# A change to a kernel

A Trainium2 kernel in Tile. Each change is traced through the code before it is run; then its result is given, and at the end why.

## The inputs

From the reference program:

~~~python
D_MODEL = 1024
BATCH = 1
SEQ = 256
DEPTH = 1
D_MIX = D_MODEL
D_POOL = D_MIX // 2
D_ATTN = D_MIX - D_POOL
POOL_WINDOWS = (2, 4, 8, 16)
N_POOL_GROUPS = len(POOL_WINDOWS)
POOL_GROUP_DIM = D_POOL // N_POOL_GROUPS
HEAD_DIM = 64
N_HEADS = D_ATTN // HEAD_DIM
DILATION_PAIRS = ((128, 1), (512, 4), (2048, 16))
Q_BLOCK = 128
D_PROJ_IN = D_POOL + 3 * D_ATTN
D_FF = 2816
N_MOD = 9
EPS = 1e-6
kernel_name = "hybrid_pool_dilated_attn_macaron_block"
_drawn_inputs = setup_inputs
def setup_inputs(seed: int = 0) -> dict:
    key = jax.random.key(seed)
    ks = jax.random.split(key, 20)
    f32 = jnp.float32
    L, D = DEPTH, D_MODEL
    def nrm(k, shape, fan_in, mult=1.0):
        return jax.random.normal(k, shape, f32) * (mult * fan_in ** -0.5)
    def gain(k, shape):
        return 1.0 + 0.05 * jax.random.normal(k, shape, f32)
    return {
        "x": jax.random.normal(ks[0], (BATCH, SEQ, D), f32),
        "c": jax.random.normal(ks[1], (BATCH, D), f32),
        "w_ada": nrm(ks[2], (L, D, N_MOD * D), D, 0.5),
        "b_ada": 0.02 * jax.random.normal(ks[3], (L, N_MOD * D), f32),
        "g_ffn1": gain(ks[4], (L, D)),
        "w1_gate": nrm(ks[5], (L, D, D_FF), D),
        "w1_up": nrm(ks[6], (L, D, D_FF), D),
        "w1_down": nrm(ks[7], (L, D_FF, D), D_FF),
        "g_mix": gain(ks[8], (L, D)),
        "w_in": nrm(ks[9], (L, D, D_PROJ_IN), D),
        "w_pool": nrm(ks[10], (L, N_POOL_GROUPS, POOL_GROUP_DIM, POOL_GROUP_DIM), POOL_GROUP_DIM),
        "pool_scale": gain(ks[11], (L, D_POOL)),
        "w_out": nrm(ks[12], (L, D_MIX, D), D_MIX),
        "g_ffn2": gain(ks[13], (L, D)),
        "w2_gate": nrm(ks[14], (L, D, D_FF), D),
        "w2_up": nrm(ks[15], (L, D, D_FF), D),
        "w2_down": nrm(ks[16], (L, D_FF, D), D_FF),
        "g_final": gain(ks[17], (D,)),
    }
def setup_inputs(seed=0):
    import zlib
    import numpy as np
    out = dict(_drawn_inputs(seed))
    spreads = {}
    factors = {'b_ada': 2.884, 'g_ffn1': 7.643, 'g_mix': 5.079, 'pool_scale': 5.448, 'g_ffn2': 7.552}
    for name, (base, spread) in spreads.items():
        noise = np.random.default_rng([zlib.crc32(name.encode()), seed]).standard_normal(out[name].shape)
        drawn = base * np.exp(spread * noise) if base else spread * noise
        out[name] = jnp.asarray(drawn.astype(out[name].dtype))
    for name, factor in factors.items():
        out[name] = (out[name] * factor).astype(out[name].dtype)
    return out
~~~

## The kernel

This version passes the check below.

~~~python
from contextlib import ExitStack
import numpy as np
import concourse.bass as bass
import concourse.tile as tile
from concourse import mybir
from concourse.bass import ts
from concourse.masks import make_identity
from concourse._compat import with_exitstack
F32 = mybir.dt.float32
F32R = mybir.dt.float32r
AF = mybir.ActivationFunctionType
ALU = mybir.AluOpType
AX = mybir.AxisListType
P = 128
S = 256
NT = S // P
D = 1024
KD = D // P
DFF = 2816
NCH = DFF // 256
NMOD = 9
HEADS = 8
DH = 64
WINDOWS = (2, 4, 8, 16)
EPS = 1e-6
SH1, SC1, GT1, SH2, SC2, GT2, SH3, SC3, GT3 = range(NMOD)
LEAD = 4
HOLD = 4
AHEAD = 5
URGENT = 400
TURN = 2
T2 = 3
WOUT = (2, 0, 1, 3)
ADA = -100
RAW = 4
PARTS = 11
def plan():
    def pairs(m):
        return [("ada", (m * KD + 2 * i, m * KD + 2 * i + 1)) for i in range(KD // 2)]
    def both(sc, sh):
        return [("ada", (sc * KD + j, sh * KD + j)) for j in range(KD)]
    def ffn(f, first):
        units = []
        for ci in range(first, NCH):
            units += [("gu", (f, ci, 0)), ("gu", (f, ci, 1))]
            if 0 < ci < NCH - HOLD + 1:
                units.append(("down", (f, ci - 1)))
        return units + [("down", (f, ci)) for ci in range(NCH - HOLD, NCH)]
    def weave(main, extra, start, stop):
        out, done = [], 0
        for i, u in enumerate(main):
            out.append(u)
            upto = min(max(i + 1 - start, 0), stop - start) * len(extra) // (stop - start)
            out += extra[done:upto]
            done = max(done, upto)
        return out
    order = []
    lead, third = both(SC1, SH1), both(SC3, SH3)
    for j in range(KD):
        order += [lead[j], ("lead", (0, j))]
    f1 = ffn(0, LEAD)
    f1 = f1[:2] + [("down", (0, ci)) for ci in range(LEAD - 1)] + f1[2:]
    order += weave(f1, pairs(GT1) + both(SC2, SH2) + pairs(GT2), 2, len(f1) - 4)
    mix = [("win", (ci, h)) for ci in (1, 2, 3, 0) for h in range(2)] + [("wout", i) for i in WOUT]
    order += weave(mix, third, 4, 10)
    f2 = ffn(1, 0)
    order += weave(f2, pairs(GT3), 8, len(f2) - 8)
    return order
def pack(inp):
    def f(name):
        return np.asarray(inp[name])
    adaT = f("w_ada")[0].T.reshape(NMOD * KD, P, D)
    gu, down = [], []
    for i in (1, 2):
        g = f(f"w{i}_gate")[0].reshape(KD, P, NCH, 256)
        u = f(f"w{i}_up")[0].reshape(KD, P, NCH, 256)
        gu.append(np.stack([g, u], axis=3))
        down.append(f(f"w{i}_down")[0].reshape(NCH, 2, P, D))
    win = f("w_in")[0].reshape(2, 4, P, 4, 512)
    wout = f("w_out")[0].reshape(4, 2, P, D)
    order = plan()
    w = np.empty((len(order), P, 2048), np.float32)
    for i, (kind, a) in enumerate(order):
        if kind == "ada":
            w[i].reshape(P, 2, D)[:] = adaT[list(a)].transpose(1, 0, 2)
        elif kind == "lead":
            w[i].reshape(P, LEAD, 2, 256)[:] = gu[a[0]][a[1], :, :LEAD]
        elif kind == "gu":
            w[i].reshape(P, 4, 2, 256)[:] = gu[a[0]][4 * a[2]:4 * a[2] + 4, :, a[1]].transpose(1, 0, 2, 3)
        elif kind == "down":
            w[i].reshape(P, 2, D)[:] = down[a[0]][a[1]].transpose(1, 0, 2)
        elif kind == "win":
            w[i].reshape(P, 4, 512)[:] = win[a[1], :, :, a[0]].transpose(1, 0, 2)
        else:
            w[i].reshape(P, 2, D)[:] = wout[a].transpose(1, 0, 2)
    vec = np.concatenate([
        f("b_ada")[0].reshape(NMOD * KD, P).T,
        f("g_ffn1")[0].reshape(KD, P).T,
        f("g_mix")[0].reshape(KD, P).T,
        f("g_ffn2")[0].reshape(KD, P).T,
        f("pool_scale")[0].reshape(4, P).T,
    ], axis=1)
    x = f("x")[0].reshape(NT, P, D).transpose(1, 0, 2).reshape(P, NT * D)
    wpool = f("w_pool")[0].transpose(1, 0, 2).reshape(P, 4 * P)
    return {
        "w": w, "vec": np.ascontiguousarray(vec), "x": np.ascontiguousarray(x),
        "c": np.ascontiguousarray(f("c")), "gf": np.ascontiguousarray(f("g_final")).reshape(1, D),
        "wpool": np.ascontiguousarray(wpool), "band": band(), "bias": bias_table(),
    }
def band():
    t = np.arange(S)
    out = np.zeros((P, 4, 2 * P + 16), np.float32)
    for g, win in enumerate(WINDOWS):
        cnt = np.minimum(t + 1, win).astype(np.float64)
        d = t[None, :] - t[:, None]
        b = np.where((d >= 0) & (d < win), 1.0 / cnt[None, :], 0.0) - (d == 0)
        out[:, g, :P + 16] = b[:P, :P + 16]
        out[:, g, P + 16:] = b[P:, P:]
    return out
def bias_table():
    d = P + np.arange(P)[:, None] - np.arange(S)[None, :]
    cnt = (d <= 128).astype(int) + (d % 4 == 0) + (d % 16 == 0)
    ok = (d >= 0) & (cnt > 0)
    out = np.empty((P, HEADS, S), np.float32)
    for h in range(HEADS):
        slope = 2.0 ** -(8.0 * (h + 1) / HEADS)
        out[:, h] = np.where(ok, slope * d - np.log(np.maximum(cnt, 1)), 1e30)
    return out.reshape(P, HEADS * S)
@with_exitstack
def block_kernel(ctx, tc, w, vec, x, c, gf, wpool, bandd, biasd, out):
    nc = tc.nc
    order = plan()
    const = ctx.enter_context(tc.tile_pool(name="const", bufs=1))
    rawp = ctx.enter_context(tc.tile_pool(name="rawp", bufs=RAW))
    hip = ctx.enter_context(tc.tile_pool(name="hip", bufs=PARTS))
    lop = ctx.enter_context(tc.tile_pool(name="lop", bufs=PARTS))
    npool = ctx.enter_context(tc.tile_pool(name="npool", bufs=3))
    work = ctx.enter_context(tc.tile_pool(name="work", bufs=2))
    dram = ctx.enter_context(tc.tile_pool(name="dram", bufs=1, space=bass.MemoryType.DRAM))
    accp = ctx.enter_context(tc.tile_pool(name="accp", bufs=4, space=bass.MemoryType.PSUM))
    psp = ctx.enter_context(tc.tile_pool(name="psp", bufs=4, space=bass.MemoryType.PSUM))
    mm = nc.tensor.matmul
    urgent = lambda: tc.high_priority(offset=URGENT)
    ffn1_pool = tc.tile_pool(name="ffn1", bufs=1, reuse_waits="tile")
    fp = [ffn1_pool.__enter__()]
    h = const.tile([P, NT * D], F32, name="h")
    crow = work.tile([P, D], F32, name="crow", tag="gt", bufs=1)[0:1, :]
    vecs = const.tile([P, vec.shape[1]], F32, name="vecs")
    nc.sync.dma_start(h[:, 0:D], x[:, 0:D])
    nc.scalar.dma_start(crow, c)
    nc.sync.dma_start(h[:, D:2 * D], x[:, D:2 * D])
    nc.scalar.dma_start(vecs, vec)
    G1, PS = NMOD * KD, NMOD * KD + 3 * KD
    mod = const.tile([P, NMOD * KD], F32, name="mod")
    acol = const.tile([P, 3 * KD], F32, name="acol")
    ident = const.tile([P, P], F32, name="ident")
    make_identity(nc, ident)
    gains = const.tile([P, 3 * KD], F32, name="gains")
    mhalf = const.tile([P, 1], F32, name="mhalf")
    nc.gpsimd.memset(mhalf, -0.5)
    deps = const.tile([P, 1], F32, name="deps")
    nc.gpsimd.memset(deps, D * EPS)
    ones = const.tile([1, P], F32, name="ones")
    nc.vector.memset(ones, 1.0)
    cb = const.tile([P, D], F32, name="cb")
    pos = [0]
    ready = {}
    done_mod = set()
    place = {u: i for i, u in enumerate(order)}
    def fetch():
        i = pos[0]
        pos[0] += 1
        kind, a = order[i]
        raw = rawp.tile([P, 2048], F32, name=f"raw{i}", tag="raw")
        nc.sync.dma_start(raw, w[i])
        if kind == "ada":
            with tc.high_priority(offset=ADA if i >= 2 * KD else 0):
              for s, m in enumerate(a):
                nc.vector.tensor_tensor_reduce(
                    raw[:, ts(s, D)], raw[:, ts(s, D)], cb, 1.0, vecs[:, m:m + 1], ALU.mult, ALU.add, mod[:, m:m + 1])
                done_mod.add(m)
            return
        his, los = [], []
        for s in range(2):
            hi = hip.tile([P, 1024], F32R, name=f"hi{i}_{s}", tag="hi")
            lo = lop.tile([P, 1024], F32R, name=f"lo{i}_{s}", tag="lo")
            n = 1024 // (2 if i == 1 else 1)
            for o in range(0, 1024, n):
                src = raw[:, s * 1024 + o:s * 1024 + o + n]
                nc.scalar.copy(hi[:, o:o + n], src)
                nc.vector.tensor_tensor(lo[:, o:o + n], src, hi[:, o:o + n].bitcast(F32), ALU.subtract)
            his.append(hi)
            los.append(lo)
        ready[(kind, a)] = (his, los)
    def cols(halves, i):
        return halves[i // 2][:, ts(i % 2, 512)]
    def want(kind, a):
        i = place[(kind, a)]
        n = sum(1 for k, _ in order[i + 1:pos[0]] if k != "ada") if pos[0] > i else -1
        while pos[0] < len(order) and n < AHEAD:
            n += order[pos[0]][0] != "ada"
            fetch()
        return ready[(kind, a)]
    def split(hi_ap, lo_ap, src):
        nc.scalar.copy(hi_ap, src)
        nc.vector.tensor_tensor(lo_ap, src, hi_ap.bitcast(F32), ALU.subtract)
    def rstd(t, tag):
        ss = work.tile([P, 2], F32, name=f"ss{tag}", tag="ss")
        for b in range(2):
            sq = work.tile([P, 512], F32, name=f"sq{tag}{b}", tag="t2", bufs=T2)
            nc.scalar.activation(sq, h[:, t * D + b * 512:t * D + b * 512 + 512], AF.Square, accum_out=ss[:, b:b + 1])
            if b == 0:
                nc.gpsimd.tensor_tensor(ss[:, 0:1], ss[:, 0:1], deps, ALU.add)
        v = work.tile([P, 1], F32, name=f"v{tag}", tag="v")
        nc.gpsimd.tensor_tensor(v, ss[:, 0:1], ss[:, 1:2], ALU.add)
        r = work.tile([P, 1], F32, name=f"r{tag}", tag="r")
        nc.gpsimd.tensor_tensor(r, v, mhalf, ALU.pow)
        return r
    def turn(src, name):
        pt = psp.tile([P, 4, P], F32, name=name, tag="ps")
        for i in range(4):
            nc.tensor.transpose(pt[:, i, :], src[:, ts(i, P)], ident)
        return pt
    def new_n(tag):
        return (npool.tile([P, KD, P], F32R, name=f"nh{tag}", tag="nh"),
                npool.tile([P, KD, P], F32R, name=f"nl{tag}", tag="nl"))
    def norm_rows(t, tag):
        r = rstd(t, tag)
        xs = []
        for b in range(2):
            xs.append(work.tile([P, 512], F32, name=f"xs{tag}{b}", tag="t2", bufs=T2))
            nc.scalar.activation(xs[b], h[:, t * D + b * 512:t * D + b * 512 + 512], AF.Copy, scale=r)
        return xs
    def norm_mod(xs, which, shm, tag):
        nh, nl = new_n(tag)
        for b in range(2):
            pt = turn(xs[b], f"xt{tag}{b}")
            with urgent():
                n32 = work.tile([P, 4, P], F32, name=f"n32{tag}{b}", tag="t2", bufs=T2)
                for i in range(4):
                    j = 4 * b + i
                    a, s = acol[:, which * KD + j:which * KD + j + 1], mod[:, shm * KD + j:shm * KD + j + 1]
                    if b == 0:
                        nc.scalar.activation(n32[:, i, :], pt[:, i, :], AF.Identity, bias=s, scale=a)
                    else:
                        nc.vector.tensor_scalar(n32[:, i, :], pt[:, i, :], a, s, ALU.mult, ALU.add)
                split(nh[:, 4 * b:4 * b + 4, :], nl[:, 4 * b:4 * b + 4, :], n32)
        return nh, nl
    def scale_cols(which, scm, lo=0, hi=KD):
        assert all(m * KD + j in done_mod for j in range(lo, hi) for m in (scm, scm - 1))
        nc.vector.scalar_tensor_tensor(
            acol[:, which * KD + lo:which * KD + hi], mod[:, scm * KD + lo:scm * KD + hi], 1.0,
            gains[:, which * KD + lo:which * KD + hi], ALU.add, ALU.mult)
    def gate_rows(gtm, factor):
        assert all(gtm * KD + j in done_mod for j in range(KD))
        pt = psp.tile([KD, P], F32, name=f"gp{gtm}", tag="ps")
        nc.tensor.transpose(pt, mod[:, ts(gtm, KD)], ident)
        sb = work.tile([KD, P], F32, name=f"gs{gtm}", tag="gs", bufs=1)
        nc.scalar.activation(sb, pt, AF.Copy, scale=factor)
        d = dram.tile([KD, P], F32, name=f"gd{gtm}", tag=f"gd{gtm}")
        nc.scalar.dma_start(d, sb)
        g = work.tile([P, D], F32, name=f"gt{gtm}", tag="gt", bufs=1)
        nc.scalar.dma_start(g, d.rearrange("(o a) b -> o (a b)", o=1).to_broadcast([P, D]))
        return g
    def residual(t, accs, g, tag):
        for b in range(2):
            tmp = work.tile([P, 512], F32, name=f"res{tag}{t}{b}", tag="t2", bufs=T2)
            nc.vector.tensor_tensor(tmp, accs[b], g[:, ts(b, 512)], ALU.mult)
            hs = h[:, t * D + b * 512:t * D + b * 512 + 512]
            nc.vector.tensor_tensor(hs, hs, tmp, ALU.add)
    def gemm(ps, nh, nl, k, whi, wlo, first, last):
        mm(ps, nh[:, k, :], whi, start=first, stop=False)
        mm(ps, nl[:, k, :], whi, start=False, stop=False)
        mm(ps, nh[:, k, :], wlo, start=False, stop=last)
    def ffn_chunk(f, ci, n, t, between={}):
        ps = psp.tile([P, 512], F32, name=f"gu{f}_{ci}_{t}", tag="ps")
        for hf in range(2):
            hi, lo = want("gu", (f, ci, hf))
            for k in range(4):
                if 4 * hf + k in between:
                    between[4 * hf + k]()
                gemm(ps, n[t][0], n[t][1], 4 * hf + k, cols(hi, k), cols(lo, k),
                     hf == 0 and k == 0, hf == 1 and k == 3)
        return ps
    def swiglu(f, ci, t, ps, pr=None):
        with urgent():
            sg = fp[0].tile([P, 256], F32, name=f"sg{f}_{ci}_{t}", tag="sg", bufs=2)
            nc.scalar.activation(sg, ps[:, 0:256], AF.Silu)
            if pr is None:
                pr = fp[0].tile([P, 256], F32, name=f"pr{f}_{ci}_{t}", tag="pr", bufs=4)
            nc.vector.tensor_tensor(pr, sg, ps[:, 256:512], ALU.mult)
        return pr
    def hidden_t(f, ci, t, pr):
        pt = psp.tile([P, 2, P], F32, name=f"ht{f}_{ci}_{t}", tag="ps")
        for i in range(2):
            nc.tensor.transpose(pt[:, i, :], pr[:, ts(i, P)], ident)
        hh = fp[0].tile([P, 2, P], F32R, name=f"hh{f}_{ci}_{t}", tag="hh", bufs=8)
        hl = fp[0].tile([P, 2, P], F32R, name=f"hl{f}_{ci}_{t}", tag="hl", bufs=8)
        with urgent():
            split(hh, hl, pt)
        return hh, hl
    def down(f, ci, t, hid, accs, banks=(0, 1)):
        hi, lo = want("down", (f, ci))
        hh, hl = hid
        for k in range(2):
            first, last = ci == 0 and k == 0, ci == NCH - 1 and k == 1
            for (a, ww, st, sp) in ((hh, hi, first, False), (hl, hi, False, False), (hh, lo, False, last)):
                for b in banks:
                    mm(accs[b], a[:, k, :], cols(ww, 2 * k + b), start=st, stop=sp)
    def new_acc(tag):
        return [[accp.tile([P, 512], F32, name=f"acc{tag}{t}{b}", tag="acc") for b in range(2)] for t in range(NT)]
    def ffn_rest(f, ci0, n, prev, accs, finish, gate):
        hid = {}
        for ci in range(ci0, NCH):
            ps0 = ffn_chunk(f, ci, n, 0)
            pr0 = swiglu(f, ci, 0, ps0)
            hid[ci - 1] = [hidden_t(f, ci - 1, t, prev[t]) for t in range(NT)]
            ps1 = ffn_chunk(f, ci, n, 1)
            pr1 = swiglu(f, ci, 1, ps1)
            if ci - 1 < NCH - HOLD:
                for t in range(NT):
                    down(f, ci - 1, t, hid[ci - 1][t], accs[t])
            prev = [pr0, pr1]
            if ci == NCH - 2:
                gate()
        last = range(NCH - HOLD, NCH)
        for ci in last[:-1]:
            down(f, ci, 0, hid[ci][0], accs[0])
        hid[NCH - 1] = [hidden_t(f, NCH - 1, t, prev[t]) for t in range(NT)]
        down(f, NCH - 1, 0, hid[NCH - 1][0], accs[0])
        after = finish(0)
        for banks in ((0, 1),) if f == 0 else ((0,), (1,)):
            for ci in last:
                if after and ci == last[TURN]:
                    after()
                down(f, ci, 1, hid[ci][1], accs[1], banks)
    for b in range(2):
        pc = psp.tile([P, 512], F32, name=f"pc{b}", tag="ps")
        mm(pc, ones, crow[:, ts(b, 512)], start=True, stop=True)
        nc.scalar.activation(cb[:, ts(b, 512)], pc, AF.Silu)
    xT = [fp[0].tile([P, 4, S], F32, name=f"xT{b}", tag="prl", bufs=2) for b in range(2)]
    xs, rs = [], []
    for t in range(NT):
        xs.append(hip.tile([P, D], F32, name=f"xs{t}", tag="hi"))
        v = work.tile([P, 1], F32, name=f"vx{t}", tag="v")
        ht = h[:, ts(t, D)]
        nc.vector.tensor_tensor_reduce(xs[t], ht, ht, 1.0, D * EPS, ALU.mult, ALU.add, v)
        rs.append(work.tile([P, 1], F32, name=f"rx{t}", tag="r"))
        nc.gpsimd.tensor_tensor(rs[t], v, mhalf, ALU.pow)
    for t in range(NT):
        nc.vector.tensor_scalar(xs[t], h[:, ts(t, D)], rs[t], None, ALU.mult)
        for b in range(2):
            pt = turn(xs[t][:, ts(b, 512)], f"xt{t}{b}")
            nc.scalar.copy(xT[b][:, :, ts(t, P)], pt)
    nc.vector.tensor_scalar(gains, vecs[:, G1:PS], float(D) ** 0.5, None, ALU.mult)
    n1 = [new_n(f"a{t}") for t in range(NT)]
    lead = [[(psp if t else accp).tile([P, 512], F32, name=f"ld{t}{ci}", tag="ps" if t else "acc")
             for t in range(NT)] for ci in range(LEAD)]
    for j in range(KD):
        hi, lo = want("lead", (0, j))
        with urgent():
            scale_cols(0, SC1, j, j + 1)
            n32 = work.tile([P, S], F32, name=f"n32a{j}", tag="t2", bufs=T2)
            nc.scalar.activation(n32, xT[j // 4][:, j % 4, :], AF.Identity, bias=mod[:, SH1 * KD + j:SH1 * KD + j + 1],
                                 scale=acol[:, j:j + 1])
            for t in range(NT):
                nh, nl = n1[t]
                split(nh[:, j, :], nl[:, j, :], n32[:, ts(t, P)])
        passes = ((0, hi), (1, hi), (0, lo))
        items = [(ci, t) for ci in range(LEAD) for t in range(NT)]
        if j < KD - 1:
            steps = [(p, it) for p in range(3) for it in items]
        else:
            steps = [(p, it) for it in items for p in range(3)]
        for p, (ci, t) in steps:
            a, ww = passes[p]
            mm(lead[ci][t], n1[t][a][:, j, :], cols(ww, ci), start=j == 0 and p == 0, stop=j == KD - 1 and p == 2)
    prl = [fp[0].tile([P, 4, 256], F32, name=f"prl{b}", tag="prl", bufs=2) for b in range(2)]
    prs = [[swiglu(0, ci, t, lead[ci][t], prl[ci // 2][:, 2 * (ci % 2) + t, :]) for t in range(NT)]
           for ci in range(LEAD)]
    nm = {}
    def finish1(t):
        with urgent():
            if t == 0:
                scale_cols(1, SC2)
            residual(t, acc[t], nm["g"], "a")
            xs = norm_rows(t, f"b{t}")
        return lambda: nm.update({t: norm_mod(xs, 1, SH2, f"b{t}")})
    ps40 = ffn_chunk(0, LEAD, n1, 0)
    pr40 = swiglu(0, LEAD, 0, ps40)
    hids = [[hidden_t(0, ci, t, prs[ci][t]) for t in range(NT)] for ci in range(2)]
    ps41 = ffn_chunk(0, LEAD, n1, 1)
    pr41 = swiglu(0, LEAD, 1, ps41)
    acc = new_acc("f0")
    for ci in range(LEAD):
        if ci > 1:
            hids.append([hidden_t(0, ci, t, prs[ci][t]) for t in range(NT)])
        for t in range(NT):
            down(0, ci, t, hids[ci][t], acc[t])
    ffn_rest(0, LEAD + 1, n1, [pr40, pr41], acc, finish1, lambda: nm.update(g=gate_rows(GT1, 0.5)))
    ffn1_pool.__exit__(None, None, None)
    mix_pool = tc.tile_pool(name="mix", bufs=1, reuse_waits="tile")
    xp = mix_pool.__enter__()
    def zchunk(ci, t, scale=1.0, between={}):
        ps = accp.tile([P, 512], F32, name=f"zp{ci}{t}", tag="acc")
        for hf in range(2):
            hi, lo = want("win", (ci, hf))
            for k in range(4):
                if 4 * hf + k in between:
                    between[4 * hf + k]()
                gemm(ps, nm[t][0], nm[t][1], 4 * hf + k, cols(hi, k), cols(lo, k),
                     hf == 0 and k == 0, hf == 1 and k == 3)
        z = xp.tile([P, 512], F32, name=f"z{ci}{t}", tag="z", bufs=4)
        with urgent():
            nc.scalar.activation(z, ps, AF.Copy, scale=scale)
        return z
    qT = xp.tile([P, 4, S], F32, name="qT")
    kT = xp.tile([P, 4, S], F32, name="kT")
    probs = {}
    def scores(hd):
        hp, o = hd // 2, (hd % 2) * DH
        ps = psp.tile([P, 384], F32, name=f"sc{hd}", tag="ps")
        mm(ps[:, 0:P], qT[o:o + DH, hp, 0:P], kT[o:o + DH, hp, 0:P], start=True, stop=True)
        mm(ps[:, P:3 * P], qT[o:o + DH, hp, P:S], kT[o:o + DH, hp, :], start=True, stop=True)
        with urgent():
            if hd % 2 == 0:
                scores.bias = xp.tile([P, 2 * S], F32, name=f"bias{hd}", tag="bias", bufs=4)
                nc.scalar.dma_start(scores.bias, biasd[:, hd * S:hd * S + 2 * S])
            bias = scores.bias[:, ts(hd % 2, S)]
            p = xp.tile([P, 384], F32, name=f"p{hd}", tag="p", bufs=3)
            mx = work.tile([P, 2], F32, name=f"mx{hd}", tag="mx", bufs=4)
            den = work.tile([P, 2], F32, name=f"den{hd}", tag="den", bufs=4)
            rec = work.tile([P, 2], F32, name=f"rec{hd}", tag="rec", bufs=4)
            for t, sl in ((0, slice(0, P)), (1, slice(P, 3 * P))):
                nc.vector.tensor_tensor_reduce(p[:, sl], ps[:, sl], bias[:, P:S] if t == 0 else bias, 1.0, 3e38,
                                               ALU.add, ALU.min, mx[:, t:t + 1])
                nc.scalar.activation(p[:, sl], p[:, sl], AF.Exp, bias=mx[:, t:t + 1], scale=-1.0,
                                     accum_out=den[:, t:t + 1])
            nc.vector.reciprocal(rec, den)
            for t, sl in ((0, slice(0, P)), (1, slice(P, 3 * P))):
                nc.vector.tensor_scalar(p[:, sl], p[:, sl], rec[:, t:t + 1], None, ALU.mult)
        probs[hd] = p
    def heads_out(hp, v, y):
        pts = []
        for hd in (2 * hp, 2 * hp + 1):
            pt = psp.tile([P, 3, P], F32, name=f"pt{hd}", tag="ps")
            for i in range(3):
                nc.tensor.transpose(pt[:, i, :], probs[hd][:, ts(i, P)], ident)
            sb = xp.tile([P, 384], F32, name=f"pts{hd}", tag="pts", bufs=2)
            with urgent():
                nc.scalar.copy(sb, pt.rearrange("p a b -> p (a b)"))
            pts.append(sb)
        ps = psp.tile([P, S], F32, name=f"yt{hp}", tag="ps")
        for e in range(2):
            hd = 2 * hp + e
            o = slice(e * DH, e * DH + DH)
            mm(ps[o, :], v[0][:, ts(hd, DH)], pts[e][:, 0:S], start=True, stop=False)
            mm(ps[o, P:S], v[1][:, ts(hd, DH)], pts[e][:, S:384], start=False, stop=True)
        with urgent():
            for t in range(NT):
                split(y[t][0][:, 4 + hp, :], y[t][1][:, 4 + hp, :], ps[:, ts(t, P)])
    def pool_group(g, u, y):
        bands = xp.tile([P, 2 * P + 16], F32, name=f"bands{g}", tag="bands", bufs=4)
        nc.scalar.dma_start(bands, bandd[:, g])
        wp = xp.tile([P, P], F32, name=f"wp{g}", tag="wp", bufs=4)
        nc.scalar.dma_start(wp, wpool[:, ts(g, P)])
        ps = psp.tile([P, S], F32, name=f"po{g}", tag="ps")
        mm(ps[:, 0:P], u[0][:, ts(g, P)], bands[:, 0:P], start=True, stop=True)
        mm(ps[:, P:S], u[1][:, ts(g, P)], bands[:, P + 16:], start=True, stop=False)
        mm(ps[:, P:P + 16], u[0][:, ts(g, P)], bands[:, P:P + 16], start=False, stop=True)
        pl = xp.tile([P, S], F32, name=f"pl{g}", tag="pl", bufs=1)
        with urgent():
            nc.scalar.copy(pl, ps)
        p2 = psp.tile([P, S], F32, name=f"pw{g}", tag="ps")
        mm(p2, wp, pl, start=True, stop=True)
        with urgent():
            sc = vecs[:, PS + g:PS + g + 1]
            for t in range(NT):
                yh, yl = y[t]
                nc.scalar.activation(yh[:, g, :], p2[:, ts(t, P)], AF.Copy, scale=sc)
                nc.vector.scalar_tensor_tensor(yl[:, g, :], p2[:, ts(t, P)], sc, yh[:, g, :].bitcast(F32),
                                               ALU.mult, ALU.subtract)
    after = finish1(1)
    QS = -DH ** -0.5
    y = [new_n(f"y{t}") for t in range(NT)]
    z = {}
    def turn_heads(name, dst, t):
        def go():
            pt = turn(z[name], f"t{name}")
            with urgent():
                nc.scalar.copy(dst[:, :, ts(t, P)], pt)
        return go
    z["q0"] = zchunk(1, 0, QS)
    z["k0"] = zchunk(2, 0, 1.0, {1: after, 3: turn_heads("q0", qT, 0)})
    z["q1"] = zchunk(1, 1, QS, {3: turn_heads("k0", kT, 0)})
    z["k1"] = zchunk(2, 1, 1.0, {3: turn_heads("q1", qT, 1)})
    sc = [lambda hd=hd: scores(hd) for hd in range(HEADS)]
    ho = [lambda hp=hp: heads_out(hp, (z["v0"], z["v1"]), y) for hp in range(HEADS // 2)]
    z["v0"] = zchunk(3, 0, 1.0, {3: turn_heads("k1", kT, 1), 5: sc[0], 7: sc[1]})
    z["v1"] = zchunk(3, 1, 1.0, {1: sc[2]})
    z["u0"] = zchunk(0, 0, 1.0, {1: ho[0], 2: sc[3], 3: sc[4], 7: ho[1]})
    sc[5]()
    z["u1"] = zchunk(0, 1, 1.0, {0: sc[6], 4: ho[2], 5: sc[7]})
    for g in range(4):
        pool_group(g, (z["u0"], z["u1"]), y)
    ho[3]()
    acc2 = new_acc("m")
    def wout(t, banks, after=None):
        for n, i in enumerate(WOUT):
            if after and n == TURN:
                after()
            hi, lo = want("wout", i)
            yh, yl = y[t]
            for kk in range(2):
                k = 2 * i + kk
                for (a, ww, st, sp) in ((yh, hi, n + kk == 0, False), (yl, hi, False, False),
                                        (yh, lo, False, n == 3 and kk == 1)):
                    for b in banks:
                        mm(acc2[t][b], a[:, k, :], cols(ww, 2 * kk + b), start=st, stop=sp)
    n3 = {}
    def finish2(t):
        with urgent():
            if t == 0:
                scale_cols(2, SC3)
            residual(t, acc2[t], nm["g2"], "m")
            xs = norm_rows(t, f"c{t}")
        return lambda: n3.update({t: norm_mod(xs, 2, SH3, f"c{t}")})
    nm["g2"] = gate_rows(GT2, 1.0)
    wout(0, (0, 1))
    after = finish2(0)
    wout(1, (0, 1), after)
    mix_pool.__exit__(None, None, None)
    ffn2_pool = tc.tile_pool(name="ffn2", bufs=1, reuse_waits="tile")
    fp[0] = ffn2_pool.__enter__()
    after = finish2(1)
    ps00 = ffn_chunk(1, 0, n3, 0)
    pr00 = swiglu(1, 0, 0, ps00)
    ps10 = ffn_chunk(1, 1, n3, 0, {1: after})
    pr10 = swiglu(1, 1, 0, ps10)
    ps01 = ffn_chunk(1, 0, n3, 1)
    pr01 = swiglu(1, 0, 1, ps01)
    acc3 = new_acc("f1")
    hid = [hidden_t(1, 0, 0, pr00)]
    ps11 = ffn_chunk(1, 1, n3, 1)
    pr11 = swiglu(1, 1, 1, ps11)
    hid.append(hidden_t(1, 0, 1, pr01))
    for t in range(NT):
        down(1, 0, t, hid[t], acc3[t])
    gfb = fp[0].tile([P, D], F32, name="gfb")
    nc.scalar.dma_start(gfb, gf.to_broadcast([P, D]))
    nc.scalar.mul(gfb, gfb, float(D) ** 0.5)
    def finish3(t):
        with urgent():
            residual(t, acc3[t], nm["g3"], "f")
            r = rstd(t, f"o{t}")
            o = fp[0].tile([P, D], F32, name=f"o{t}", tag="o", bufs=2)
            for b in range(2):
                sl = ts(b, 512)
                nc.vector.tensor_tensor(o[:, sl], h[:, t * D + b * 512:t * D + b * 512 + 512], gfb[:, sl], ALU.mult)
            nc.vector.tensor_scalar(o[:, 0:512], o[:, 0:512], r, None, ALU.mult)
            nc.sync.dma_start(out[t * P:(t + 1) * P, 0:512], o[:, 0:512])
            nc.scalar.activation(o[:, 512:D], o[:, 512:D], AF.Copy, scale=r)
            nc.scalar.dma_start(out[t * P:(t + 1) * P, 512:D], o[:, 512:D])
    ffn_rest(1, 2, n3, [pr10, pr11], acc3, finish3, lambda: nm.update(g3=gate_rows(GT3, 0.5)))
    finish3(1)
    ffn2_pool.__exit__(None, None, None)
_INS = ["w", "vec", "x", "c", "gf", "wpool", "band", "bias"]
_OUTS = [((S, D), "float32")]
def kernel(**inputs):
    import concourse.bacc as _bacc
    from concourse.bass_utils import run_bass_kernel_spmd as _run
    packed = pack(inputs)
    nc = _bacc.Bacc("TRN2", target_bir_lowering=False, num_devices=1)
    arrays, args = {}, []
    for name in _INS:
        a = np.ascontiguousarray(packed[name])
        arrays[f"in_{name}_dram"] = a
        args.append(nc.dram_tensor(f"in_{name}_dram", a.shape, mybir.dt.from_np(a.dtype), kind="ExternalInput").ap())
    for i, (shape, dtype) in enumerate(_OUTS):
        dt = mybir.dt.from_np(np.dtype(dtype))
        args.append(nc.dram_tensor(f"out_{i}_dram", shape, dt, kind="ExternalOutput").ap())
    with tile.TileContext(nc) as tc:
        block_kernel(tc, *args)
    r = _run(nc, [arrays], core_ids=[0])
    return np.asarray(r.results[0]["out_0_dram"]).reshape(1, S, D)
~~~

## The check

Each version is built for the chip and then run in the instruction-level simulator with its race detector on. The run must end, and the outputs must be finite and agree with the reference within bounds. A version can fail by a data race, a semaphore race, a deadlock, NaN or inf, wrong values, a read of memory that it has not written, or a refusal by the build. The simulator fills memory that was never written with NaN and refuses most reads of bytes that still belong to an earlier tile. Tile gives a tile its slot at its first write; tiles of one tag take their slots in the order in which the code first writes them, while other ready work may be reordered; a deadlock over slots is found when the kernel is built.

## Change 1, to the kernel above

~~~diff
--- before.py
+++ after.py
@@ -551,16 +551,30 @@
     nc.scalar.mul(gfb, gfb, float(D) ** 0.5)
     def finish3(t):
         with urgent():
-            residual(t, acc3[t], nm["g3"], "f")
-            r = rstd(t, f"o{t}")
             o = fp[0].tile([P, D], F32, name=f"o{t}", tag="o", bufs=2)
-            for b in range(2):
-                sl = ts(b, 512)
-                nc.vector.tensor_tensor(o[:, sl], h[:, t * D + b * 512:t * D + b * 512 + 512], gfb[:, sl], ALU.mult)
-            nc.vector.tensor_scalar(o[:, 0:512], o[:, 0:512], r, None, ALU.mult)
-            nc.sync.dma_start(out[t * P:(t + 1) * P, 0:512], o[:, 0:512])
-            nc.scalar.activation(o[:, 512:D], o[:, 512:D], AF.Copy, scale=r)
-            nc.scalar.dma_start(out[t * P:(t + 1) * P, 512:D], o[:, 512:D])
+            ss = work.tile([P, 4], F32, name=f"sso{t}", tag="sso", bufs=1)
+            ht, g = h[:, ts(t, D)], nm["g3"]
+            for part in (((0, 512),), ((512, 768), (768, D))):
+                acc_b = acc3[t][part[0][0] // 512]
+                for a, b in part:
+                    nc.vector.tensor_tensor(o[:, a:b], acc_b[:, a % 512:(b - 1) % 512 + 1], g[:, a:b], ALU.mult)
+                for a, b in part:
+                    nc.vector.tensor_tensor(ht[:, a:b], ht[:, a:b], o[:, a:b], ALU.add)
+                for a, b in part:
+                    sq = work.tile([P, 512], F32, name=f"sqo{t}{a}", tag="t2", bufs=T2)
+                    n = (a + 256) // 512 + a // 768
+                    nc.scalar.activation(sq[:, 0:b - a], ht[:, a:b], AF.Square, accum_out=ss[:, n:n + 1])
+                for a, b in part:
+                    nc.vector.tensor_tensor(o[:, a:b], ht[:, a:b], gfb[:, a:b], ALU.mult)
+            nc.vector.tensor_scalar(ss[:, 3:4], ss[:, 0:1], ss[:, 1:2], D * EPS, ALU.add, ALU.add)
+            v = work.tile([P, 1], F32, name=f"vo{t}", tag="v")
+            nc.vector.tensor_tensor(v, ss[:, 2:3], ss[:, 3:4], ALU.add)
+            r = work.tile([P, 1], F32, name=f"ro{t}", tag="r")
+            nc.gpsimd.tensor_tensor(r, v, mhalf, ALU.pow)
+            nc.vector.tensor_scalar(o[:, 0:576], o[:, 0:576], r, None, ALU.mult)
+            nc.sync.dma_start(out[t * P:(t + 1) * P, 0:576], o[:, 0:576])
+            nc.scalar.activation(o[:, 576:D], o[:, 576:D], AF.Copy, scale=r)
+            nc.scalar.dma_start(out[t * P:(t + 1) * P, 576:D], o[:, 576:D])
     ffn_rest(1, 2, n3, [pr10, pr11], acc3, finish3, lambda: nm.update(g3=gate_rows(GT3, 0.5)))
     finish3(1)
     ffn2_pool.__exit__(None, None, None)
~~~

### Trace

1. Hunks in the diff's order; there is one hunk, in `finish3(t)`.
 a. `residual(...)` and `rstd(...)` go. With them go their `t2` tiles `res...`/`sq...` and the `ss` tile of tag "ss".
 b. `o` (tag "o", bufs=2) is now created first and is also the scratch for the gated accumulator.
 c. New tile `ss` [P, 4] F32, tag "sso", bufs=1, in `work`.
 d. A loop over two parts handles multiply, add into `h`, Square with `accum_out=ss[:, n:n + 1]`, and multiply by `gfb`. It touches `acc3[t][0..1]`, `g3`, `h` and tag "t2".
 e. The sums are joined: `ss[:, 3:4]`, then `v` (tag "v"), then `r` (tag "r").
 f. The final scale and stores split at column 576 instead of 512.

2. Accumulator slices. `acc_b = acc3[t][part[0][0] // 512]` gives bank tile 0 for part 0 and 512 // 512 = 1 for part 1. The slice `a % 512:(b - 1) % 512 + 1` gives 0:512 for (0, 512), 0:256 for (512, 768), and 256:(1023 % 512) + 1 = 256:512 for (768, 1024). The widths 512, 256 and 256 match `o[:, a:b]` and `g[:, a:b]`. VectorE takes one PSUM input and one SBUF input, which is legal. This closes.

3. Order against the matmuls. For t=1, `down(f, ci, 1, hid[ci][1], accs[1], banks)` runs bank tile 0 over the four last chunks, then bank tile 1. The stop matmul on each tile (`ci == NCH - 1 and k == 1`) is written before `finish3(1)`. Each accumulator is its own tile in its own bank, so Tile orders the read behind that matmul. For t=0 the read follows `down(f, NCH - 1, 0, ...)`. No open race is seen.

4. Where does each Square put its sum? The index line is `n = (a + 256) // 512 + a // 768`.
 - a=0: 256 // 512 = 0, plus 0 // 768 = 0, so n=0 and the write goes to `ss[:, 0:1]`.
 - a=512: 768 // 512 = 1, plus 512 // 768 = 0, so n=1 and the write goes to `ss[:, 1:2]`.
 - a=768: 1024 // 512 = 2, plus 768 // 768 = 1, so n=3 and the write goes to `ss[:, 3:4]`.
 The columns written are 0, 1 and 3. Column 2 receives nothing.

5. Is column 2 read, and does anything else write it first? `nc.vector.tensor_scalar(ss[:, 3:4], ss[:, 0:1], ss[:, 1:2], D * EPS, ALU.add, ALU.add)` writes column 3, overwriting the sum of the third slice. Next comes `nc.vector.tensor_tensor(v, ss[:, 2:3], ss[:, 3:4], ALU.add)`, which reads column 2. The name `ss` here is the new tile of tag "sso". The `ss` inside `rstd` is a different tile of tag "ss", and no other line uses "sso". There is no memset of it. The read of `ss[:, 2:3]` therefore has no writer, for t=0 and again for t=1.

6. Could the slot hold old finite data? `work` is entered once and stays open for the whole kernel, and "sso" is a separate tag with its own single slot. For t=0 no earlier tile occupied that slot under this tag. Bytes 8 to 11 of each partition's 16 are never written in the run, so they hold the simulator's NaN fill. For t=1 the slot is the same one, and its column 2 was not written at t=0 either; any bytes left there would still not be this tile's. The first execution of the `v` line for t=0 thus meets unwritten memory on every schedule.

7. What follows if the read is not stopped: `v` is NaN + finite, and `r` from `ALU.pow` with -0.5 is NaN. Both `o[:, 0:576]` and `o[:, 576:D]` are scaled by `r`, so all of `out` is NaN. The NaN is a consequence of the unwritten read, and the read comes first.

8. The lost third sum. Even with a zero in column 2, the value in column 3 would lack the squares of columns 768 to 1023, about a quarter of the row. The root would be off by roughly 15 percent. This is a second effect of the same index and is met later than step 5.

9. Accumulator rewrite in column 3. The ScalarE `accum_out` write at a=768 and the VectorE write of `ss[:, 3:4]` are two writers of the same bytes on different engines. Tile records write-after-write on the tile and puts a semaphore there, so no race arises.

10. Tag "t2" has T2 = 3 slots. Each call makes three `sqo` tiles, each written by one activation and never read, so a slot frees when its activation ends. No cycle of slots forms. Tag "sso" with bufs=1: t=1 waits for the `v` read of t=0, and that read waits on nothing belonging to t=1. No deadlock is found.

11. In-place use of `o`. The product from PSUM is written into `o[:, a:b]`, the add into `ht` reads it, and `nc.vector.tensor_tensor(o[:, a:b], ht[:, a:b], gfb[:, a:b], ALU.mult)` overwrites it. All three are VectorE instructions. The Trainium skill warns that DRAIN alone does not make a same-engine read-after-write safe, but Tile tracks these accesses and supplies the waits. Square reads `ht` after the add, and the later multiply only reads `ht`, so those two may run together.

12. Tail. `o[:, 0:576]` on VectorE spans both parts, and both were written by the `gfb` multiplies. `o[:, 576:D]` on ScalarE is 448 wide. The two ranges are disjoint, and the stores cover 0:576 and 576:1024 of the same rows, so every output column is stored once. The operands `r`, `v` and `mhalf` are [P, 1] in SBUF, and GpSimd touches no PSUM. Space grows by one small tile.

13. Weighing. Slices, banks, slots and stores hold. The index formula sends the third partial sum to column 3 instead of 2, and `ss[:, 2:3]` is read with no writer. That is certain on every schedule and is met at the first `finish3(0)`. NaN in the output and the lost sum only follow from it. The forecast is a stop on a read of memory never written, with NaN as the nearest alternative label.

Verdict before the run: it reads memory that it has not written, or goes out of bounds (chance of passing: 2 in 100).

### Result

The version read memory that it had not written, or went out of bounds.

~~~text
RuntimeError: Attempt to read data for sbuf tensor sso0_4041 (id: 763) accessed memory that's uninitialized
~~~

## Trying a fix

Steps 4 and 5 found this fault. The message's `sso0_4041` is the tile `ss` named `sso0`, made at `finish3(0)`; its column 2 has no writer because `a // 768` adds 1 at a=768. A repair can send that third sum to column 2 while columns 0 and 1 stay.

~~~diff
--- before.py
+++ after.py
@@ -563,5 +563,5 @@
                 for a, b in part:
                     sq = work.tile([P, 512], F32, name=f"sqo{t}{a}", tag="t2", bufs=T2)
-                    n = (a + 256) // 512 + a // 768
+                    n = (a + 256) // 512
                     nc.scalar.activation(sq[:, 0:b - a], ht[:, a:b], AF.Square, accum_out=ss[:, n:n + 1])
                 for a, b in part:
~~~

For a = 0, 512 and 768 the index is now 0, 1 and 2, so every column that `v` needs is written and column 3 holds only the joined first two sums plus `D * EPS`. All three slice sums then enter the root once. No tile, slot or store changes, so space and slot order stay as in the failing version. The remaining risk is a later fault in the new tail that the stop hid; the slices and widths check out. Chance of passing: 95 in 100.

The patched version passed the check.

The run confirms that the third sum now reaches the column that `v` reads, and that slots, space and values hold within the bounds; the patched version was not run on a chip. The patch cures the fault. It gives up no overlap and no part of the change: the split sums and the store border at 576 stay. Another place to mend would be the read side, by taking the third sum from column 3 and joining the first two in column 2.

## Why change 1 failed

The rule that decides the case is the check's: a VectorE read of SBUF memory never written is refused. Before the change, `rstd` wrote `ss[:, b:b + 1]` for b = 0 and 1 and read exactly those two columns, so each read had its writer.

A chip would be harmed too, by the code's own arithmetic (not run): `r` would come from whatever bytes the unwritten column held, without the squares of the last slice, and it scales the whole row.

The trace in hindsight. The forecast was right. Step 4 decided it by working out the columns written, and step 5 found the read without a writer. The result settles step 6's doubt whether old finite data might be met: the message calls the tile of t=0 uninitialized. The lost third sum of step 8 is real by the code, and the patched version does not have it. The race checks of steps 3 and 9 are not settled by this stop. The slot check of step 10 is borne out by it, since a deadlock over slots is found when the kernel is built and this version was built and reached the simulator. The patched version keeps the lines of steps 3 and 10 unchanged, and it passed. It does not test step 9, since its third sum goes to column 2 and column 3 has only one writer.

To carry over. When partial sums go to columns chosen by a computed index, work the index out for every slice and match the set of columns written against the set read. Check also whether a later combining write lands on one of them.
